# A change to a kernel

A Trainium2 kernel in raw Bass. Each change is traced through the code before it is run; then its result is given, and at the end why.

## The inputs

From the reference program:

~~~python
D_MODEL = 2048
BATCH = 1
SEQ = 256
DEPTH = 1
CHUNK = 64
Q_BLOCK = 128
FOX_HEADS = 8
FOX_HEAD_DIM = 128
FOX_WIDTH = FOX_HEADS * FOX_HEAD_DIM
HG_HEADS = 8
HG_KEY_DIM = 128
HG_VAL_DIM = 128
HG_KW = HG_HEADS * HG_KEY_DIM
HG_VW = HG_HEADS * HG_VAL_DIM
PEER_HEADS = 8
PEER_NKEYS = 128
PEER_EXPERTS = PEER_NKEYS * PEER_NKEYS
PEER_DKEY = 256
PEER_HALF = PEER_DKEY // 2
PEER_TOPK = 16
PEER_TOK_BLOCK = 128
EPS = 1e-6
SPLIT_SIZES = (FOX_WIDTH, FOX_WIDTH, FOX_WIDTH, FOX_HEADS,
               HG_KW, HG_KW, HG_VW, HG_VW,
               D_MODEL, D_MODEL)
N_IN = sum(SPLIT_SIZES)
kernel_name = "fox_hgrn2_peer_gated_hybrid"
_drawn_inputs = setup_inputs
def setup_inputs(seed: int = 0) -> dict:
    key = jax.random.key(seed)
    ks = jax.random.split(key, 16)
    f32 = jnp.float32
    nrm = lambda k, shape, s: (jax.random.normal(k, shape, f32) * s)
    return {
        "x": nrm(ks[0], (BATCH, SEQ, D_MODEL), 1.0),
        "norm1_g": 1.0 + nrm(ks[1], (DEPTH, D_MODEL), 0.02),
        "w_in": nrm(ks[2], (DEPTH, D_MODEL, N_IN), D_MODEL ** -0.5),
        "fox_f_bias": 2.0 + nrm(ks[3], (DEPTH, FOX_HEADS), 0.1),
        "hg_lb_logits": nrm(ks[4], (DEPTH + 1, HG_KW), 0.1),
        "hg_norm_g": 1.0 + nrm(ks[5], (DEPTH, HG_VW), 0.02),
        "w_a_up": nrm(ks[6], (DEPTH, FOX_WIDTH, D_MODEL), FOX_WIDTH ** -0.5),
        "w_b_up": nrm(ks[7], (DEPTH, HG_VW, D_MODEL), HG_VW ** -0.5),
        "w_o": nrm(ks[8], (DEPTH, D_MODEL, D_MODEL), D_MODEL ** -0.5),
        "norm2_g": 1.0 + nrm(ks[9], (DEPTH, D_MODEL), 0.02),
        "peer_wq": nrm(ks[10], (DEPTH, D_MODEL, PEER_HEADS * PEER_DKEY), D_MODEL ** -0.5),
        "peer_keys": nrm(ks[11], (DEPTH, PEER_HEADS, 2, PEER_NKEYS, PEER_HALF), PEER_HALF ** -0.5),
        "peer_u": nrm(ks[12], (DEPTH, PEER_EXPERTS, D_MODEL), D_MODEL ** -0.5),
        "peer_v": nrm(ks[13], (DEPTH, PEER_EXPERTS, D_MODEL), (PEER_HEADS * PEER_TOPK) ** -0.5),
        "norm_f_g": 1.0 + nrm(ks[14], (D_MODEL,), 0.02),
    }
def setup_inputs(seed=0):
    import zlib
    import numpy as np
    out = dict(_drawn_inputs(seed))
    spreads = {}
    factors = {'norm1_g': 4.518,
     'fox_f_bias': 3.882,
     'hg_lb_logits': 8.0,
     'hg_norm_g': 21.357,
     'norm2_g': 64.0,
     'norm_f_g': 7.763}
    for name, (base, spread) in spreads.items():
        noise = np.random.default_rng([zlib.crc32(name.encode()), seed]).standard_normal(out[name].shape)
        drawn = base * np.exp(spread * noise) if base else spread * noise
        out[name] = __import__('jax').numpy.asarray(drawn.astype(out[name].dtype))
    for name, factor in factors.items():
        out[name] = (out[name] * factor).astype(out[name].dtype)
    return out
~~~

## The kernel

This version passes the check below. Parts that the changes do not touch are left out, as marked.

~~~python
import numpy as np
import concourse.bass as bass
from concourse import mybir
from contextlib import ExitStack
P = 128
S = 256
NT = S // P
D = 2048
KD = D // P
H = 8
HW = H * P
GW = 512
# ... lines 13 to 15 left out
TOPK = 16
NSEL = H * TOPK
# ... lines 18 to 25 left out
def units_of(g):
    narrow = G_AUP <= g < G_GB or (G_GB <= g < G_WO and (g - G_GB) % 2)
    return (HW if narrow else D) // P // UK
UNIT0 = [sum(units_of(i) for i in range(g)) for g in range(G_END + 1)]
LEVELS = 8
MASKED = LEVELS - 1
SLOTS = 8
# ... lines 33 to 40 stand in the diff
VHALF = (slice(0, 768), slice(768, DW))
# ... lines 42 to 55 stand in the diff
    uses = [("vectors", 0)] + [(f"h{n}", n % 2) for n in range(4)]
    for lv in range(MASKED):
# ... lines 58 to 60 left out
    for pair in range(4):
# ... lines 62 to 70 left out
def use_number(name):
    half, count = half_of(name), 0
    for other, h in USES:
        count += h == half
# ... lines 75 to 98 stand in the diff
class Chain:
    def __init__(self, engine, sem):
        self.engine, self.sem, self.n, self.turn = engine, sem, 0, 0
    def link(self, instruction):
        self.n += 1
        instruction.then_inc(self.sem, 1)
        self.engine.wait_ge(self.sem, self.n + self.turn)
# ... lines 106 to 110 left out
def build(nc, x, norm1_g, w_in, fox_f_bias, hg_lb_logits, hg_norm_g, w_a_up, w_b_up, w_o, norm2_g,
          peer_wq, peer_keys, peer_u, v_gather, v_dense, norm_f_g, out):
    fp32, u32, f32r = mybir.dt.float32, mybir.dt.uint32, mybir.dt.float32r
    ALU, ACT, AX = mybir.AluOpType, mybir.ActivationFunctionType, mybir.AxisListType
# ... lines 115 to 125 left out
    with ctx:
        def sb(name, shape, dt=fp32):
            return ctx.enter_context(nc.sbuf_tensor(name, shape, dt))
        def sem(name):
            return ctx.enter_context(nc.semaphore(name))
        ident = sb("ident", [P, P])
# ... lines 132 to 134 left out
        wff = sb("wff", [P, KD, H])
# ... lines 136 to 142 left out
        gsum = sb("gsum", [P, 2, H])
# ... lines 144 to 146 left out
        def at(name, kib, shape, dt=fp32):
            return nc.alloc_sbuf_tensor_at(name, [P, *shape], dt, offset=arena_at + int(kib * 1024))
        X = at("X", 0, [NT, D])
# ... lines 150 to 154 left out
        slots = [at(f"slots{j}", kib, [D]) for j, kib in enumerate(ROW_AT)]
# ... lines 156 to 158 left out
        N1 = at("N1", 112, [NT, D])
# ... lines 160 to 162 left out
        h2T_lo = at("h2T_lo", 128, [KD, S], f32r)
        ya_hi = at("ya_hi", 128, [H, S], f32r)
        ya_lo = at("ya_lo", 136, [H, S], f32r)
        V1 = at("V1", 144, [NT * HW])
        T1 = at("T1", 152, [16 * S])
# ... lines 168 to 181 stand in the diff
            lo, room[0] = room[0], room[0] + int(np.prod(shape)) * 4
            assert room[0] <= 16 * 1024
            return nc.alloc_sbuf_tensor_at(name, [P, *shape], dt, offset=arena_at + 96 * 1024 + lo)
        hid_sum = fox_mask[:, :].rearrange("p (t k) -> p t k", t=NT)
# ... lines 186 to 192 stand in the diff
            assert spot[0] <= 12 * 1024
# ... lines 194 to 200 stand in the diff
        o_hg = Z1[:, 0:8 * S].rearrange("p (t f) -> p t f", t=NT)
        hg_v, hg_gate = N1[:, :, 0:HW], N1[:, :, HW:D]
        fqT = Z2[:, 0:8 * S].rearrange("p (h s) -> p h s", h=H)
        fkT = Z2[:, 8 * S:16 * S].rearrange("p (h s) -> p h s", h=H)
        pqT = T2[:, D:2 * D].rearrange("p (a u s) -> p a u s", a=2, s=S)
# ... lines 206 to 223 left out
        iota_p = ff_room[:, S:S + P]
        acc = ctx.enter_context(nc.psum_tensor("acc", [P, 2, 2 * GW], fp32))
        scr = ctx.enter_context(nc.psum_tensor("scr", [P, 2, 2 * GW], fp32))
        vbank = scr[:, 1, 0:GW]
        iota_ps, iota16_ps = vbank[:, 0:P], vbank[:, P:P + TOPK]
# ... lines 229 to 234 stand in the diff
        hi_ready, lo_ready = sem("hi_ready"), sem("lo_ready")
# ... lines 236 to 259 left out
        h_used = sem("h_used")
        shifted, gate_exp, expert_ready = sem("shifted"), sem("gate_exp"), sem("expert_ready")
        granted, granted_w = sem("granted"), sem("granted_w")
# ... lines 263 to 268 stand in the diff
            sem("a_one"), sem("a_dist"), [sem("a_ready0"), sem("a_ready1_pool"), sem("a_ready1_dve"), sem("a_ready1_act")], sem("b_hot_ready"), sem("hot_used"), sem("scattered"))
        start_landed = [sem(f"start_landed{j}") for j in range(CRING)]
# ... lines 271 to 277 left out
        def _(sp):
            sp.dma_start(vec[:, :], hg_lb_logits.rearrange("l (h p) -> (l h) p", p=P)).then_inc(vec_in, 16)
            for t in (1, 0):
                sp.dma_start(X[:, t, :], x_d[:, t, :]).then_inc(x_in[t], 16)
            sp.dma_start(gain1, norm1_g.partition_broadcast(P).rearrange("q l f -> q (l f)")).then_inc(gain1_in, 16)
            def load(src, cols, m, u, wait=True):
# ... lines 284 to 294 left out
            sp.dma_start(wff[:, :, :], w_in_d[:, :, COL_FF:COL_FF + H]).then_inc(small_in, 16)
            sp.dma_start(ff_bias[:, :], fox_f_bias.rearrange("l h -> h l")).then_inc(small_in, 16)
# ... lines 297 to 302 left out
            with sp.Fori(0, 4) as i:
                for m in range(units_of(G_GB)):
                    load(w_in_d, ds(COL_GB + i * GW, GW), m, UNIT0[G_GB] + m + 6 * i)
                for m in range(units_of(G_GB + 1)):
                    load(w_b_d, ds(i * GW, GW), m, UNIT0[G_GB + 1] + m + 6 * i)
            load_loop(G_WO, 4, w_o_d, 0)
# ... lines 309 to 317 stand in the diff
            for n in range(RAWS, BLOCKS):
                sp.wait_ge(v_ready, 2 * (n - RAWS) + 2)
                sp.sem_inc(granted_w, 1)
                load_v(n)
            for n in range(2 * NT):
                t, cols = n // 2, slice(n % 2 * D // 2, (n % 2 + 1) * D // 2)
                sp.wait_ge(y_ready, n + 1)
                sp.dma_start(out_d[:, t, cols], X[:, t, cols]).then_inc(out_done, 16)
            sp.wait_ge(out_done, 16 * 2 * NT)
        @block.gpsimd
        def _(pool):
# ... lines 329 to 358 left out
            for lv in range(LEVELS):
# ... lines 360 to 362 left out
                e_lo, e_up = halves(level[lv % 2], size)
# ... lines 364 to 376 left out
            pool.wait_ge(merged_split, 4)
# ... lines 378 to 385 stand in the diff
                    pool.wait_ge(group_done, G_END)
                if uses_before(q, j):
# ... lines 388 to 421 stand in the diff
                pool.sem_inc(granted, 1)
                pool.indirect_dma_start(starts[s % CRING][:, :], None, v_gather[:, :],
                                        bass.IndirectOffsetOnAxis(ap=expert[:, s // NSEL, s % NSEL:s % NSEL + 1], axis=0)
                                        ).then_inc(start_landed[s % CRING], 16)
        @block.scalar
        def _(act):
            a = nc.scalar
            def hi(g, m, i=0, per=0):
# ... lines 430 to 433 left out
                a.activation(w_hi[:, m % 2, :, :], raw[:, m % 2, :, :], ACT.Copy).then_inc(hi_ready, 1)
# ... lines 435 to 584 left out
            for t in range(NT):
                a.activation(N1[:, t, :], N1[:, t, :], ACT.Copy, scale=stat[:, 3, t:t + 1]).then_inc(h2_ready, 1)
            hi(G_WQ + 1, 2)
            hi(G_WQ + 1, 3)
# ... lines 589 to 634 stand in the diff
                last.then_inc(a_dist, 1)
# ... lines 636 to 681 stand in the diff
                act.wait_ge(v_landed[n % RAWS], 16 * (n // RAWS + 1))
                if n >= 2:
                    act.wait_ge(v_used, 2 * (n - 2) + 2)
# ... lines 685 to 691 stand in the diff
                act.wait_ge(squared, 1 + 4 * NT + n + 1)
# ... lines 693 to 695 left out
        def _(dve):
# ... lines 697 to 699 left out
            for free in (*acc_free, gb_used):
                dve.sem_inc(free, 1)
            for free in (hot_used, scattered):
                dve.sem_inc(free, 2)
# ... lines 704 to 757 left out
            def copy_group(g, to):
                dve.wait_ge(group_done, g + 1)
                src = acc[:, g % 2, :]
                if len(to.shape) == 3:
                    src = src.rearrange("p (t n) -> p t n", t=NT)
# ... lines 763 to 828 left out
            def place(lv):
# ... lines 830 to 837 left out
                for side in range(2):
                    half = scratch(f"{stem}{'ab'[side]}")
                    to = attn[:, side * H:(side + 1) * H, :]
# ... lines 841 to 1084 left out
            def select_part(t, pair, part):
                us, hs = slice(4 * pair, 4 * pair + 4), slice(2 * pair, 2 * pair + 2)
                ks = slice(2 * pair * TOPK, 2 * (pair + 1) * TOPK)
# ... lines 1088 to 1126 left out
                if part == 7:
# ... lines 1128 to 1130 left out
                    v.tensor_copy(expert[:, t, ks], flat).then_inc(expert_ready, 1)
# ... lines 1132 to 1134 left out
            def copy_q(n):
                copy_group(G_WQ + n, T2[:, D + n % 2 * 2 * GW:D + (n % 2 + 1) * 2 * GW])
                copied(G_WQ + n)
                dve.sem_inc(q_copied, 1)
            def copy_scores(n):
                half = scratch(f"score{n}")
                for t in range(NT):
                    link(v.tensor_scalar(scores[t][:, 4 * n:4 * n + 4, :],
                                         scr[:, half, t * GW:(t + 1) * GW].rearrange("p (u n) -> p u n", n=P),
                                         stat[:, 3, t:t + 1], None, ALU.mult))
# ... lines 1145 to 1154 stand in the diff
                                       ).then_inc(row_used[j], 1)
            lo(G_WQ + 1, 0)
# ... lines 1157 to 1186 left out
            copy_q(3)
            later_part(0)
# ... lines 1189 to 1201 stand in the diff
                    token = slice(n * SC + c, n * SC + c + 1)
# ... lines 1203 to 1241 stand in the diff
                        dot(q)
                    if q % FOUR == 1:
                        for n in parts(i):
# ... lines 1245 to 1273 stand in the diff
                dve.wait_ge(start_landed[s % CRING], 16 * (s // CRING + 1))
                if s:
                    dve.wait_ge(x_added, s)
                v.scalar_tensor_tensor(out=X[:, t, 0:CW], in0=starts[s % CRING][:, :], scalar=weight[:, t, k:k + 1],
                                       in1=X[:, t, 0:CW], op0=ALU.mult, op1=ALU.add).then_inc(x_added, 1)
            low_e(0)
            for n in range(BLOCKS):
                dve.wait_ge(v_hi_ready, n + 1)
                for c, cols in enumerate(VHALF):
                    if n:
                        dve.wait_ge(v_used, 2 * (n - 1) + c + 1)
                    v.tensor_tensor(v_lo[:, cols], v_raw[n % RAWS][:, cols], v_hi[:, n % 2, cols].bitcast(fp32),
                                    ALU.subtract).then_inc(v_ready, 1)
# ... lines 1287 to 1302 left out
        def _(pe):
            t_ = nc.tensor
# ... lines 1305 to 1310 left out
            def transposed_unit(g, m, src, i=0, per=0):
# ... lines 1312 to 1316 left out
                for k in range(UK):
                    kk = m * UK + k
                    for f in range(FB):
                        to, cols = acc[:, g % 2, f * S:(f + 1) * S], slice(f * P, (f + 1) * P)
# ... lines 1321 to 1327 left out
            def natural_unit(g, m, src, i=0, per=0):
# ... lines 1329 to 1333 left out
                for k in range(UK):
                    kk = m * UK + k
                    for t in range(NT):
                        to, cols = acc[:, g % 2, t * GW:(t + 1) * GW], slice(t * P, (t + 1) * P)
# ... lines 1338 to 1354 left out
            def transpose_norm(name, n):
                half = enter(name)
                for k in range(4):
                    for t in range(NT):
                        at0 = k * S + t * P
# ... lines 1360 to 1398 left out
            to = scr[0:H, half, 0:S]
# ... lines 1400 to 1418 left out
            def hg_output(t):
                half = enter(f"o{t}")
                for h in range(H):
                    to, cols = scr[:, half, h * P:(h + 1) * P], slice(h * P, (h + 1) * P)
# ... lines 1423 to 1431 left out
            def logits(pair):
                half = enter(f"qk{pair}")
                for b in range(2):
                    h = 2 * pair + b
                    for t in range(NT):
                        at0, width = b * GW + (0, P)[t], (t + 1) * P
                        to = scr[:, half, at0:at0 + width]
# ... lines 1439 to 1540 left out
            def turn_ij(t):
                if t:
                    pe.wait_ge(gateT_ready, t)
                pe.wait_ge(expert_ready, 4 * t + 4)
# ... lines 1545 to 1581 stand in the diff
                e_cols = slice(n % 2 * P, (n % 2 + 1) * P)
                for c in range(2):
                    pe.wait_ge(v_ready, 2 * n + c + 1)
                    for t in range(NT):
                        flat = (acc, scr)[t][:, :, :].rearrange("p a n -> p (a n)")
                        eh, el = e_hi[:, n // 2 % 2, t, e_cols], e_lo[:, n // 2 % 2, t, e_cols]
                        for at0, end in VPIECES[c]:
                            to, cols = flat[:, at0:end], slice(at0, end)
# ... lines 1590 to 1614 left out
~~~

## The check

Each version is built for the chip and then run in the instruction-level simulator with its race detector on. The run must end, and the outputs must be finite and agree with the reference within bounds. A version can fail by a data race, a semaphore race, a deadlock, NaN or inf, wrong values, a read of memory that it has not written, or a refusal by the build. The simulator fills memory that was never written with NaN and refuses most reads of bytes that still belong to an earlier tile. The race detector takes semaphore waits and drains, with what follows from them, as order. Queue order serves between TensorE's matmuls and transposes, except in the row-tile case below; on another engine it does not order a compute instruction's write after an earlier compute instruction's read, whatever the distance. It also counts as data races, when nothing orders them, two engines on one PSUM bank and 32-partition quadrant, reads included; two matmuls from different row tiles of one tiling mode into one bank and quadrant; and two Pool instructions in which different Q7 cores both read or both write the same 16 partitions, the cores being counted from each operand's start partition. A wait on an engine's compute instruction covers its earlier compute instructions. Most reads of SBUF or PSUM bytes last written under another tensor's name are refused, padding included.

## Change 1, to the kernel above

~~~diff
--- before.py
+++ after.py
@@ -33,8 +33,12 @@
 GATHERS = NT * NSEL
 FOUR = 4
 GROUPS = GATHERS // FOUR
-ROW_AT = (24, 152, 32, 40, 48, 56, 64, 72, 80, 88)
-LAST_TEN = 124
+ROW_AT = (24, 152, 32, 40, 48, 56, 64, 72, 80, 88, 112, 160, 188)
+FIRST_TEN, LAST_TEN = 10, 124
+LAST_EIGHT = 204
+LATE_ROWS = (6, 7, 8, 11, 12, 9, 10)
+PHASES = (0, NSEL, NSEL + NSEL // 2, GATHERS)
+HALF = P // 2
 SC = 4
 CW = 640
 DW = D - CW
@@ -42,14 +46,17 @@
 VPIECES = (((0, 512), (512, 768)), ((768, 1024), (1024, DW)))
 BLOCKS = P
 BATCHES = P // SC
+SCATTERS = NT * BATCHES
+IN_GATHERS = SCATTERS - BATCHES // 2
 CRING = 5
 RAWS = 3
 PIECES = 4
-SPREAD_FROM, SPREAD_TWICE = 35, 57
+SPREAD_FROM, SPREAD_TWICE = 35, 43
 IJ_GROUP = 45
 ACT_WEIGHTS = SPREAD_TWICE - SPREAD_FROM
-AHEAD_FROM = 47
-PLACES = 8
+AHEAD_FROM, AHEAD = 60, 2
+PLACE_AT = (109.5, 184, 160, 162, 164, 166, 188, 190, 192, 194)
+PLACES = len(PLACE_AT)
 NEG = -1.0e30
 TANH_A, TANH_B = 0.7978845608028654, 0.044715
 def scratch_uses():
@@ -75,24 +82,32 @@
         if other == name:
             return count
 def on_pool(q):
-    return q % FOUR == FOUR - 1 and FOUR <= q < GATHERS - 1
+    return q % FOUR == FOUR - 1 and FOUR <= q < GATHERS - 1 and q != NSEL - 1
+def phase_of(q):
+    return (q >= PHASES[1]) + (q >= PHASES[2])
 def buffer_of(q):
     if q < FOUR:
         return q
     if q < LAST_TEN:
-        return (q - FOUR) % len(ROW_AT)
-    return 2 + (q - LAST_TEN) % SLOTS
+        return (q - FOUR) % FIRST_TEN
+    if q < LAST_EIGHT:
+        return 2 + (q - LAST_TEN) % SLOTS
+    return LATE_ROWS[(q - LAST_EIGHT) % len(LATE_ROWS)]
 def uses_before(q, j):
     return sum(buffer_of(p) == j for p in range(q))
 def spread(g):
-    twice = 2 * max(0, g - SPREAD_TWICE)
-    first = max(0, min(g, SPREAD_TWICE) - SPREAD_FROM) + twice
-    return range(min(BATCHES, first), min(BATCHES, first + (g >= SPREAD_FROM) + (g >= SPREAD_TWICE)))
+    def until(g):
+        late = GROUPS - SPREAD_TWICE
+        return (max(0, min(g, SPREAD_TWICE) - SPREAD_FROM)
+                + max(0, g - SPREAD_TWICE) * (IN_GATHERS - SPREAD_TWICE + SPREAD_FROM) // late)
+    return range(until(g), until(g + 1))
+def weighted_first(n):
+    return n < IN_GATHERS and (n < ACT_WEIGHTS or n % 2 == 0)
 def parts(g):
     first = 3 + g + (g + 3) // 4
     return range(min(56, first), min(56, first + 1 + (g % 4 == 0)))
 def maker(n):
-    return "dve" if n % PLACES == 7 else "act" if n % PLACES == 3 else "pool"
+    return "act" if n < AHEAD or n == 12 else "dve" if n == 9 else "pool"
 def halves(a, size):
     blocks = a.rearrange("p (n u h) -> p n u h", u=2, h=size // 2)
     return blocks[:, :, 0, :], blocks[:, :, 1, :]
@@ -168,14 +183,13 @@
         T2 = at("T2", 168, [16 * S])
         A2 = at("A2", 184, [3 * HW])
         masks = at("masks", 196, [LEVELS, P])
-        weight_of1 = at("weight_of1", 32, [P, P])
-        weight_of = [[at(f"weight_of0_{q}", kib, [P // PIECES, P]) for q, kib in enumerate((16, 128, 144, 168))],
-                     [weight_of1[:, q * P // PIECES:(q + 1) * P // PIECES, :] for q in range(PIECES)]]
+        weight_of0 = [at(f"weight_of0_{q}", kib, [P // PIECES, P]) for q, kib in enumerate((16, 128, 144, 168))]
+        weight_of1 = at("weight_of1", 32, [2, P, HALF])
         v_raw = [at(f"v_raw{n}", kib, [DW]) for n, kib in enumerate((112, 117.5, 105))]
         v_hi, v_lo = at("v_hi", 184, [2, DW], f32r), at("v_lo", 160, [DW], f32r)
         e_hi, e_lo = at("e_hi", 97, [2, NT, 2 * P], f32r), at("e_lo", 101, [2, NT, 2 * P], f32r)
         gain_f = at("gain_f", 16, [D])
-        starts = [at(f"starts{n}", kib, [CW]) for n, kib in enumerate((123, 125.5, 195, 197.5, 165.5))]
+        starts = [at(f"starts{n}", kib, [CW]) for n, kib in enumerate((123, 125.5, 197.5, 195, 165.5))]
         ff_room = at("ff_room", 200, [2 * KB])
         room = [0]
         def carve(name, *shape, dt=fp32):
@@ -186,7 +200,7 @@
         weight, gate, hid = carve("weight", NT, NSEL), carve("gate", NSEL), carve("hid", 2, NSEL)
         ijT, gateT = carve("ijT", NT, 2, P), carve("gateT", NT, P)
         hot_a, hot_b = carve("hot_a", 2, SC, P), carve("hot_b", 2, SC, P)
-        hot_a1 = [at(f"hot_a1_{n}", kib, [SC, P]) for n, kib in enumerate((160, 162, 164, 166, 184, 188, 190, 192))]
+        hot_a1 = [at(f"hot_a1_{n}", kib, [SC, P]) for n, kib in enumerate(PLACE_AT)]
         spot = [0]
         def spare(name, *shape, dt=fp32):
             lo, spot[0] = spot[0], spot[0] + int(np.prod(shape)) * 4
@@ -194,7 +208,8 @@
             return nc.alloc_sbuf_tensor_at(name, [P, *shape], dt, offset=arena_at + 184 * 1024 + lo)
         topv, topf, topi = spare("topv", 16, TOPK), spare("topf", 16, TOPK), spare("topi", 16, TOPK, dt=u32)
         best = spare("best", NT, NSEL)
-        expert = at("expert", 200, [NT, NSEL], u32)
+        expert, expert_twice = at("expert", 200, [NT, NSEL], u32), at("expert_twice", 201.5, [2, HALF], u32)
+        turned = wff[:, :, :].rearrange("p k h -> p (k h)")
         bpos, bposf, rest = spare("bpos", 3, NSEL, dt=u32), spare("bposf", 3, NSEL), spare("rest", 2 * P)
         ij = spare("ij", NT, 2, NSEL)
         q_hg, k_hg = Z1[:, 0:8 * S], Z1[:, 8 * S:16 * S]
@@ -229,6 +244,7 @@
         topf_ps = vbank[:, 144:208].rearrange("p (h c k) -> p h c k", h=2, c=2)
         top_second = vbank[:, 208:240].rearrange("p (h k) -> p h k", h=2)
         bpos_ps = vbank[:, 240:304].bitcast(u32).rearrange("p (c m) -> p c m", c=2)
+        hid_ps = scr[:, 0, 2 * P:3 * P]
         ij_ps, expert_ps = vbank[:, 304:336], vbank[:, 336:368]
         x_in, gain1_in, vec_in, small_in = [sem("x_in0"), sem("x_in1")], sem("gain1_in"), sem("vec_in"), sem("small_in")
         raw_landed = [sem("raw_landed0"), sem("raw_landed1")]
@@ -263,6 +279,7 @@
         row_landed = [sem(f"row_landed{j}") for j in range(len(ROW_AT))]
         row_used = [sem(f"row_used{j}") for j in range(len(ROW_AT))]
         h2_rows, product_ready = sem("h2_rows"), sem("product_ready")
+        experts_in, rows_in, hid_landed = [sem(f"experts_in{p}") for p in range(4)], sem("rows_in"), sem("hid_landed")
         tanh_in, tanh_ready, weight_ready = sem("tanh_in"), sem("tanh_ready"), sem("weight_ready")
         ij_landed, ij_ready, gate_landed, gateT_ready = sem("ij_landed"), sem("ij_ready"), sem("gate_landed"), sem("gateT_ready")
         a_one, a_dist, a_ready, b_hot_ready, hot_used, scattered = (
@@ -309,9 +326,26 @@
             load_loop(G_WQ, 4, wq_d, 0)
             def load_v(n):
                 sp.dma_start(v_raw[n % RAWS][:, :], v_dense[:, n, :]).then_inc(v_landed[n % RAWS], 16)
+            def double_experts(pair):
+                sp.wait_ge(expert_ready, 4 + pair + 1)
+                ks = slice(2 * pair * TOPK, 2 * (pair + 1) * TOPK)
+                cs = slice(pair * TOPK, (pair + 1) * TOPK)
+                for u in range(2):
+                    for r in range(2):
+                        sp.dma_start(expert_twice[r * HALF:(r + 1) * HALF, u, cs].rearrange("p (h k) -> p h k", h=2),
+                                     expert[u * HALF:(u + 1) * HALF, 1, ks].rearrange(
+                                         "p (h r k) -> p h r k", h=2, r=2)[:, :, r, :]).then_inc(experts_in[pair], 16)
+            double_experts(0)
+            double_experts(1)
+            sp.wait_ge(product_ready, sum(map(on_pool, range(NSEL))))
+            for r in range(2):
+                sp.dma_start(N1[r * HALF:(r + 1) * HALF, 0, :], N1[0:HALF, 1, :]).then_inc(rows_in, 16)
+            sp.wait_ge(rows_in, 32)
+            sp.dma_start(N1[0:HALF, 1, :], N1[HALF:P, 1, :]).then_inc(rows_in, 16)
+            double_experts(2)
+            double_experts(3)
             sp.wait_ge(h_used, 1)
             load_v(0)
-            sp.wait_ge(h_used, 2)
             load_v(1)
             sp.wait_ge(scattered, 2 + NT * P // SC)
             load_v(2)
@@ -378,8 +412,15 @@
             pool.dma_start(gain2, norm2_g.partition_broadcast(P).rearrange("q l f -> q (l f)")).then_inc(gain2_in, 16)
             def gather(q):
                 t, k, j = q // NSEL, q % NSEL, buffer_of(q)
-                if k % (2 * TOPK) == 0:
+                index = expert_twice[:, k // HALF, k % HALF:k % HALF + 1] if t else expert[:, 0, k:k + 1]
+                if t == 0 and k % (2 * TOPK) == 0:
                     pool.wait_ge(expert_ready, q // (2 * TOPK) + 1)
+                if t and k < HALF and k % TOPK == 0:
+                    pool.wait_ge(experts_in[k // TOPK], 64)
+                if j == 10 and not uses_before(q, j):
+                    pool.wait_ge(product_ready, sum(map(on_pool, range(PHASES[2]))))
+                if j == 12 and not uses_before(q, j):
+                    pool.wait_ge(ij_ready, NT)
                 if q == 0:
                     pool.wait_ge(group_done, G_WQ)
                 if q == 2 * FOUR:
@@ -388,34 +429,40 @@
                     pool.wait_ge(row_used[j], uses_before(q, j))
                 pool.sem_inc(granted, 1)
                 pool.indirect_dma_start(slots[j][:, :], None, u_rows,
-                                        bass.IndirectOffsetOnAxis(ap=expert[:, t, k:k + 1], axis=0)
+                                        bass.IndirectOffsetOnAxis(ap=index, axis=0)
                                         ).then_inc(row_landed[j], 16)
             def product(q):
                 j = buffer_of(q)
                 pool.wait_ge(row_landed[j], 16 * (uses_before(q, j) + 1))
-                g.tensor_tensor(slots[j][:, :], slots[j][:, :], N1[:, q // NSEL, :], ALU.mult).then_inc(product_ready, 1)
+                if q >= NSEL:
+                    pool.wait_ge(rows_in, (32, 48)[phase_of(q) - 1])
+                g.tensor_tensor(slots[j][:, :], slots[j][:, :], N1[:, phase_of(q) // 2, :], ALU.mult
+                                ).then_inc(product_ready, 1)
             pool.wait_ge(h2_ready, NT)
             for n in range(GROUPS):
                 for q in range(FOUR * n, FOUR * n + FOUR):
                     gather(q)
                 if on_pool(FOUR * n - 1):
                     product(FOUR * n - 1)
-            pool.wait_ge(ij_ready, 2)
-            for n in range(PLACES, BATCHES):
+            for j in (11, 12):
+                pool.wait_ge(row_used[j], uses_before(GATHERS, j))
+            for n in range(AHEAD, BATCHES // 2):
                 if maker(n) == "pool":
-                    pool.wait_ge(hot_used, 2 + BATCHES + n - PLACES + 1)
+                    if n >= PLACES:
+                        pool.wait_ge(hot_used, 2 + IN_GATHERS + n - PLACES + 1)
                     pool.sem_inc(granted, 1)
                     for c in range(SC):
-                        last = g.tensor_scalar(hot_a1[n % PLACES][:, c, :], iota_p, ijT[:, 1, 0, n * SC + c:n * SC + c + 1],
+                        token = HALF + n * SC + c
+                        last = g.tensor_scalar(hot_a1[n % PLACES][:, c, :], iota_p, ijT[:, 1, 0, token:token + 1],
                                                None, ALU.is_equal)
                     last.then_inc(a_ready[1], 1)
-            pool.wait_ge(h_used, 2)
+            pool.wait_ge(h_used, 1)
             for s in range(NT * NSEL):
                 if s == NSEL:
                     pool.wait_ge(v_used, 2 * P // PIECES)
                     pool.dma_start(gain_f[:, :], norm_f_g.rearrange("(l f) -> l f", l=1).partition_broadcast(P)
                                    .rearrange("q l f -> q (l f)")).then_inc(gain_f_in, 16)
-                if s == CRING - 1:
+                if s == CRING - 2:
                     pool.wait_ge(scattered, 2 + NT * P // SC)
                 if s >= CRING:
                     pool.wait_ge(x_added, s - CRING + 1)
@@ -589,46 +636,47 @@
             with act.Fori(0, 2) as i:
                 for m in range(4):
                     hi(G_WQ + 2, m, i, 4)
-            def rows_to_psum(t):
+            def rows_to_psum(phase):
                 act.wait_ge(h2_ready, NT)
-                if t:
-                    for q in range(NSEL - SLOTS, NSEL):
+                if phase:
+                    act.wait_ge(rows_in, (32, 48)[phase - 1])
+                    for q in range(PHASES[phase] - SLOTS, PHASES[phase]):
                         if not on_pool(q):
                             act.wait_ge(row_used[buffer_of(q)], uses_before(q + 1, buffer_of(q)))
                 for half in range(2):
-                    if t == 0:
+                    if phase == 0:
                         act.wait_ge(acc_free[half], 1 + G_END // 2)
-                    a.activation(acc[:, half, :], N1[:, t, half * 2 * GW:(half + 1) * 2 * GW], ACT.Copy
+                    a.activation(acc[:, half, :], N1[:, phase // 2, half * 2 * GW:(half + 1) * 2 * GW], ACT.Copy
                                  ).then_inc(h2_rows, 1)
             def sum_product(q):
                 act.wait_ge(product_ready, sum(map(on_pool, range(q + 1))))
                 row = slots[buffer_of(q)][:, :]
                 a.activation(row, row, ACT.Copy, accum_out=hid_sum[:, q // NSEL, q % NSEL:q % NSEL + 1]
                              ).then_inc(row_used[buffer_of(q)], 1)
-            def weight_curves(t):
-                act.wait_ge(shifted, t + 1)
-                a.activation(gate[:, :], gate[:, :], ACT.Exp).then_inc(gate_exp, 1)
-                act.wait_ge(tanh_in, t + 1)
+            def weight_curves(w):
+                if w < NT:
+                    act.wait_ge(shifted, w + 1)
+                    a.activation(gate[:, :], gate[:, :], ACT.Exp).then_inc(gate_exp, 1)
+                act.wait_ge(tanh_in, w + 1)
                 a.activation(hid[:, 0, :], hid[:, 0, :], ACT.Tanh).then_inc(tanh_ready, 1)
-            def scatter_out(t, n):
-                act.wait_ge(hot_used, 2 + t * BATCHES + n + 1)
-                src = scr[:, n % 2, SC * P:2 * SC * P].rearrange("p (s a) -> p s a", a=P)
-                tokens = slice(n * SC, (n + 1) * SC)
-                if t:
-                    a.activation(weight_of1[:, :, tokens].rearrange("p a s -> p s a"), src, ACT.Copy
+            def scatter_out(m):
+                act.wait_ge(hot_used, 2 + m + 1)
+                src = scr[:, m % 2, SC * P:2 * SC * P].rearrange("p (s a) -> p s a", a=P)
+                if m >= BATCHES:
+                    if m == BATCHES:
+                        for j in range(2, 6):
+                            act.wait_ge(row_used[j], uses_before(GATHERS, j))
+                    u, at0 = divmod((m - BATCHES) * SC, HALF)
+                    a.activation(weight_of1[:, u, :, at0:at0 + SC].rearrange("p a s -> p s a"), src, ACT.Copy
                                  ).then_inc(scattered, 1)
                     return
                 for q in range(PIECES):
                     w = P // PIECES
-                    to = weight_of[t][q][:, :, tokens].rearrange("p a s -> p s a")
+                    to = weight_of0[q][:, :, m * SC:(m + 1) * SC].rearrange("p a s -> p s a")
                     last = a.activation(to, src[:, :, q * w:(q + 1) * w], ACT.Copy)
                 last.then_inc(scattered, 1)
-            def hot_first(t, n):
-                if t == 0:
-                    act.wait_ge(hot_used, 1 + n)
-                elif n >= PLACES:
-                    act.wait_ge(hot_used, 2 + BATCHES + n - PLACES + 1)
-                to = hot_a1[n % PLACES][:, :, :] if t else hot_a[:, n % 2, :, :]
+            def one_hots(to, m, last_ready):
+                t, n = divmod(m, BATCHES)
                 for c in range(SC):
                     last = a.activation(to[:, c, :], iota_p, ACT.Abs, scale=-1.0,
                                         bias=ijT[:, t, 0, n * SC + c:n * SC + c + 1])
@@ -636,46 +684,60 @@
                 made[0] += 1
                 act.wait_ge(a_dist, made[0])
                 last = a.activation(to, to, ACT.Relu, scale=-1.0, bias=1.0)
-                if t == 0 and n < ACT_WEIGHTS:
+                if weighted_first(m):
                     last.then_inc(a_one, 1)
-                    act.wait_ge(a_one, n + 1)
+                    weighed[0] += 1
+                    act.wait_ge(a_one, weighed[0])
                     for c in range(SC):
                         last = a.activation(to[:, c, :], to[:, c, :], ACT.Copy,
-                                            scale=gateT[:, 0, n * SC + c:n * SC + c + 1])
-                last.then_inc(a_ready[3 if t else 0], 1)
-            made = [0]
+                                            scale=gateT[:, t, n * SC + c:n * SC + c + 1])
+                last.then_inc(last_ready, 1)
+            def hot_first(m):
+                if m == BATCHES:
+                    act.wait_ge(gateT_ready, 2)
+                act.wait_ge(hot_used, 1 + m)
+                one_hots(hot_a[:, m % 2, :, :], m, a_ready[0])
+            def hot_late(n):
+                if n >= PLACES:
+                    act.wait_ge(hot_used, 2 + IN_GATHERS + n - PLACES + 1)
+                one_hots(hot_a1[n % PLACES][:, :, :], IN_GATHERS + n, a_ready[3])
+            made, weighed = [0], [0]
             rows_to_psum(0)
             for i in range(GROUPS):
                 if i == GROUPS // 2 - 1:
                     rows_to_psum(1)
+                if i == PHASES[2] // FOUR:
+                    rows_to_psum(2)
                 if on_pool(FOUR * i + FOUR - 1):
                     sum_product(FOUR * i + FOUR - 1)
-                if i == GROUPS // 2 + 1:
-                    weight_curves(0)
+                for w in range(NT):
+                    if i == PHASES[w + 1] // FOUR + 1:
+                        weight_curves(w)
                 if i == SPREAD_FROM:
                     act.wait_ge(gateT_ready, 1)
-                    hot_first(0, 0)
-                for n in spread(i):
-                    if n + 1 < BATCHES:
-                        hot_first(0, n + 1)
-                    scatter_out(0, n)
+                    hot_first(0)
+                for m in spread(i):
+                    if m + 1 < IN_GATHERS:
+                        hot_first(m + 1)
+                    scatter_out(m)
                 if i == AHEAD_FROM:
                     act.wait_ge(ij_ready, 2)
-                if AHEAD_FROM <= i < AHEAD_FROM + PLACES:
-                    hot_first(1, i - AHEAD_FROM)
-            weight_curves(1)
-            for n in range(BATCHES):
-                if n + 6 < BATCHES and n + 6 >= PLACES and maker(n + 6) == "act":
-                    hot_first(1, n + 6)
-                scatter_out(1, n)
+                if AHEAD_FROM <= i < AHEAD_FROM + AHEAD:
+                    hot_late(i - AHEAD_FROM)
+            weight_curves(2)
+            for n in range(BATCHES // 2):
+                if AHEAD <= n + 4 < BATCHES // 2 and maker(n + 4) == "act":
+                    hot_late(n + 4)
+                scatter_out(IN_GATHERS + n)
             act.wait_ge(scattered, 2 + NT * P // SC)
             def high_e(pair):
                 if pair >= 2:
                     act.wait_ge(v_used, 4 * pair - 4)
                 q, at0 = 2 * pair // (P // PIECES), 2 * pair % (P // PIECES)
-                for t in range(NT):
-                    last = a.activation(e_hi[:, pair % 2, t, :],
-                                        weight_of[t][q][:, at0:at0 + 2, :].rearrange("p a s -> p (a s)"), ACT.Copy)
+                a.activation(e_hi[:, pair % 2, 0, :],
+                             weight_of0[q][:, at0:at0 + 2, :].rearrange("p a s -> p (a s)"), ACT.Copy)
+                last = a.activation(e_hi[:, pair % 2, 1, :].rearrange("p (a u s) -> p u a s", a=2, u=2),
+                                    weight_of1[:, :, 2 * pair:2 * pair + 2, :], ACT.Copy)
                 last.then_inc(e_hi_ready, 1)
             high_e(0)
             for n in range(BLOCKS):
@@ -685,7 +747,7 @@
                 a.activation(v_hi[:, n % 2, :], v_raw[n % RAWS][:, :], ACT.Copy).then_inc(v_hi_ready, 1)
                 if n % 2 and n + 1 < BLOCKS:
                     high_e((n + 1) // 2)
-            junk = weight_of[1][0][:, :, :].rearrange("p a s -> p (a s)")[:, 0:D]
+            junk = weight_of1[:, 0, :, :].rearrange("p a s -> p (a s)")[:, 0:D]
             for n in range(NT):
                 act.wait_ge(y_summed, n + 1)
                 a.activation(junk, X[:, n, :], ACT.Square, accum_out=stat[:, 0, n:n + 1]).then_inc(squared, 1)
@@ -1145,10 +1207,14 @@
                 dve.sem_inc(scr_free[half], 1)
             def dot(q):
                 t, k, j = q // NSEL, q % NSEL, buffer_of(q)
-                row = N1[:, t, :]
-                if q >= FOUR and k >= 2:
-                    dve.wait_ge(h2_rows, 2 * t + 2)
+                phase = phase_of(q)
+                if q >= FOUR and q - PHASES[phase] >= 2:
+                    dve.wait_ge(h2_rows, 2 * phase + 2)
                     row = acc[:, :, :].rearrange("p a n -> p (a n)")
+                else:
+                    if phase:
+                        dve.wait_ge(rows_in, (32, 48)[phase - 1])
+                    row = N1[:, phase // 2, :]
                 dve.wait_ge(row_landed[j], 16 * (uses_before(q, j) + 1))
                 v.scalar_tensor_tensor(out=slots[j][:, :], in0=slots[j][:, :], scalar=1.0, in1=row,
                                        op0=ALU.mult, op1=ALU.mult, accum_out=hid_sum[:, t, k:k + 1]
@@ -1189,13 +1255,16 @@
             later_part(1)
             copy_scores(3)
             v.tensor_copy(iota_ps, iota_p)
+            v.tensor_copy(turned[:, 0:HALF], ident[:, HALF:P])
+            v.tensor_copy(turned[:, HALF:P], ident[:, 0:HALF])
             link(v.tensor_copy(iota16_ps, iota16[:, :]))
             later_part(2)
-            def hot_second(t, n):
-                dve.wait_ge(hot_used, t * BATCHES + 1 + n)
-                if t == 0 and n < ACT_WEIGHTS:
+            def hot_second(m):
+                t, n = divmod(m, BATCHES)
+                dve.wait_ge(hot_used, 1 + m)
+                if weighted_first(m):
                     v.tensor_tensor(hot_b[:, n % 2, :, :], iota_ps.unsqueeze(1).to_broadcast([P, SC, P]),
-                                    ijT[:, 0, 1, n * SC:(n + 1) * SC].unsqueeze(2).to_broadcast([P, SC, P]),
+                                    ijT[:, t, 1, n * SC:(n + 1) * SC].unsqueeze(2).to_broadcast([P, SC, P]),
                                     ALU.is_equal).then_inc(b_hot_ready, 1)
                     return
                 for c in range(SC):
@@ -1203,39 +1272,49 @@
                     last = v.tensor_scalar(hot_b[:, n % 2, c, :], iota_ps, ijT[:, t, 1, token], gateT[:, t, token],
                                            ALU.is_equal, ALU.mult)
                 last.then_inc(b_hot_ready, 1)
-            def hot_first(n):
-                dve.wait_ge(hot_used, 2 + BATCHES + n - PLACES + 1)
+            def hot_late(n):
+                if n >= PLACES:
+                    dve.wait_ge(hot_used, 2 + IN_GATHERS + n - PLACES + 1)
+                tokens = slice(HALF + n * SC, HALF + (n + 1) * SC)
                 v.tensor_tensor(hot_a1[n % PLACES][:, :, :], iota_ps.unsqueeze(1).to_broadcast([P, SC, P]),
-                                ijT[:, 1, 0, n * SC:(n + 1) * SC].unsqueeze(2).to_broadcast([P, SC, P]),
+                                ijT[:, 1, 0, tokens].unsqueeze(2).to_broadcast([P, SC, P]),
                                 ALU.is_equal).then_inc(a_ready[2], 1)
-            def weights(t):
+            def weights(w):
+                t = min(w, 1)
                 for j in range(len(ROW_AT)):
-                    dve.wait_ge(row_used[j], uses_before((t + 1) * NSEL, j))
-                g3 = gate[:, :].rearrange("p (h k) -> p h k", h=H)
-                b3 = best[:, t, :].rearrange("p (h k) -> p h k", h=H)
-                v.tensor_tensor(g3, b3, b3[:, :, 0:1].to_broadcast([P, H, TOPK]), ALU.subtract).then_inc(shifted, 1)
-                dve.wait_ge(gate_exp, t + 1)
-                link(v.tensor_reduce(gsum[:, 0, :], g3, AX.X, ALU.add))
-                link(v.reciprocal(gsum[:, 1, :], gsum[:, 0, :]))
-                link(v.tensor_tensor(g3, g3, gsum[:, 1, :].unsqueeze(2).to_broadcast([P, H, TOPK]), ALU.mult))
-                z, w = hid_sum[:, t, :], hid[:, 0, :]
-                link(v.tensor_tensor(w, z, z, ALU.mult))
-                link(v.tensor_scalar(w, w, TANH_A * TANH_B, TANH_A, ALU.mult, ALU.add))
-                v.tensor_tensor(w, w, z, ALU.mult).then_inc(tanh_in, 1)
-                dve.wait_ge(tanh_ready, t + 1)
-                link(v.scalar_tensor_tensor(out=hid[:, 1, :], in0=w, scalar=1.0, in1=z, op0=ALU.add, op1=ALU.mult))
+                    if uses_before(PHASES[w + 1], j):
+                        dve.wait_ge(row_used[j], uses_before(PHASES[w + 1], j))
+                if w < NT:
+                    g3 = gate[:, :].rearrange("p (h k) -> p h k", h=H)
+                    b3 = best[:, t, :].rearrange("p (h k) -> p h k", h=H)
+                    v.tensor_tensor(g3, b3, b3[:, :, 0:1].to_broadcast([P, H, TOPK]), ALU.subtract).then_inc(shifted, 1)
+                    dve.wait_ge(gate_exp, w + 1)
+                    link(v.tensor_reduce(gsum[:, 0, :], g3, AX.X, ALU.add))
+                    link(v.reciprocal(gsum[:, 1, :], gsum[:, 0, :]))
+                    link(v.tensor_tensor(g3, g3, gsum[:, 1, :].unsqueeze(2).to_broadcast([P, H, TOPK]), ALU.mult))
+                z, h = hid_sum[:, 0, :], hid[:, 0, :]
+                if w:
+                    dve.wait_ge(hid_landed, w)
+                    z = hid[:, 1, :]
+                    link(v.tensor_copy(z, hid_ps))
+                link(v.tensor_tensor(h, z, z, ALU.mult))
+                link(v.tensor_scalar(h, h, TANH_A * TANH_B, TANH_A, ALU.mult, ALU.add))
+                v.tensor_tensor(h, h, z, ALU.mult).then_inc(tanh_in, 1)
+                dve.wait_ge(tanh_ready, w + 1)
+                link(v.scalar_tensor_tensor(out=hid[:, 1, :], in0=h, scalar=1.0, in1=z, op0=ALU.add, op1=ALU.mult))
                 v.scalar_tensor_tensor(out=weight[:, t, :], in0=hid[:, 1, :], scalar=0.5, in1=gate[:, :],
                                        op0=ALU.mult, op1=ALU.mult).then_inc(weight_ready, 1)
-                dve.wait_ge(weight_ready, t + 1)
+                dve.wait_ge(weight_ready, w + 1)
             def copy_ij(t):
                 dve.wait_ge(ij_landed, t + 1)
                 v.tensor_copy(ijT[:, t, :, :], scr[:, 0, 0:2 * P].rearrange("p (c s) -> p c s", c=2)
                               ).then_inc(ij_ready, 1)
                 dve.wait_ge(ij_ready, t + 1)
-            def copy_gate(t):
-                dve.wait_ge(gate_landed, t + 1)
-                v.tensor_copy(gateT[:, t, :], scr[:, 0, 0:P]).then_inc(gateT_ready, 1)
-                dve.wait_ge(gateT_ready, t + 1)
+            def copy_gate(w):
+                dve.wait_ge(gate_landed, w + 1)
+                tokens = slice(HALF if w == 2 else 0, P)
+                v.tensor_copy(gateT[:, min(w, 1), tokens], scr[:, 0, tokens]).then_inc(gateT_ready, 1)
+                dve.wait_ge(gateT_ready, w + 1)
             for i in range(GROUPS):
                 for q in range(FOUR * i, FOUR * i + FOUR):
                     if q >= FOUR and not on_pool(q):
@@ -1245,29 +1324,33 @@
                             later_part(n)
                 if i == GROUPS // 2 - 1:
                     copy_ij(0)
-                if i == GROUPS // 2 + 1:
-                    weights(0)
-                    dve.sem_inc(h_used, 1)
-                if i == GROUPS // 2 + 2:
-                    copy_gate(0)
+                for w in range(NT):
+                    if i == PHASES[w + 1] // FOUR + 1:
+                        weights(w)
+                    if i == PHASES[w + 1] // FOUR + 2:
+                        copy_gate(w)
                 if i == IJ_GROUP:
                     copy_ij(1)
-                for n in spread(i):
-                    hot_second(0, n)
-            weights(1)
+                for m in spread(i):
+                    hot_second(m)
+            weights(2)
             dve.sem_inc(h_used, 1)
-            copy_gate(1)
-            for n in range(BATCHES):
-                if n + 6 < BATCHES and n + 6 >= PLACES and maker(n + 6) == "dve":
-                    hot_first(n + 6)
-                hot_second(1, n)
+            copy_gate(2)
+            for n in range(BATCHES // 2):
+                if n + 4 < BATCHES // 2 and maker(n + 4) == "dve":
+                    hot_late(n + 4)
+                hot_second(IN_GATHERS + n)
             def low_e(pair):
                 dve.wait_ge(e_hi_ready, pair + 1)
                 q, at0 = 2 * pair // (P // PIECES), 2 * pair % (P // PIECES)
-                for t in range(NT):
-                    last = v.tensor_tensor(e_lo[:, pair % 2, t, :],
-                                           weight_of[t][q][:, at0:at0 + 2, :].rearrange("p a s -> p (a s)"),
-                                           e_hi[:, pair % 2, t, :].bitcast(fp32), ALU.subtract)
+                v.tensor_tensor(e_lo[:, pair % 2, 0, :],
+                                weight_of0[q][:, at0:at0 + 2, :].rearrange("p a s -> p (a s)"),
+                                e_hi[:, pair % 2, 0, :].bitcast(fp32), ALU.subtract)
+                blocks = "p (a u s) -> p u a s"
+                last = v.tensor_tensor(e_lo[:, pair % 2, 1, :].rearrange(blocks, a=2, u=2),
+                                       weight_of1[:, :, 2 * pair:2 * pair + 2, :],
+                                       e_hi[:, pair % 2, 1, :].bitcast(fp32).rearrange(blocks, a=2, u=2),
+                                       ALU.subtract)
                 last.then_inc(e_ready, 1)
             def add_start(s):
                 t, k = s // NSEL, s % NSEL
@@ -1545,37 +1628,54 @@
                 for c in range(2):
                     last = t_.transpose(scr[:, 0, c * P:(c + 1) * P], ij[:, t, c, :], ident[:, :])
                 last.then_inc(ij_landed, 1)
-            def turn_gate(t):
-                pe.wait_ge(ij_ready, t + 1)
-                pe.wait_ge(weight_ready, t + 1)
-                t_.transpose(scr[:, 0, 0:P], weight[:, t, :], ident[:, :]).then_inc(gate_landed, 1)
-            def scatter(t, n):
-                pe.wait_ge(scattered, t * BATCHES + 1 + n)
-                if t == 0:
-                    pe.wait_ge(a_ready[0], n + 1)
-                elif n < PLACES:
-                    pe.wait_ge(a_ready[3], n + 1)
+            def turn_gate(w):
+                pe.wait_ge(ij_ready, min(w, 1) + 1)
+                pe.wait_ge(weight_ready, w + 1)
+                t_.transpose(scr[:, 0, 0:P], weight[:, min(w, 1), :], ident[:, :]).then_inc(gate_landed, 1)
+            def fold_hid(w):
+                pe.wait_ge(ij_ready, NT)
+                pe.wait_ge(gateT_ready, w)
+                for j in range(len(ROW_AT)):
+                    if uses_before(PHASES[w + 1], j):
+                        pe.wait_ge(row_used[j], uses_before(PHASES[w + 1], j))
+                for r in range(2):
+                    rows = slice(r * HALF, (r + 1) * HALF)
+                    to = hid_ps.rearrange("p (h r k) -> p h r k", h=H, r=2)[:, :, r, :]
+                    for u in range(w):
+                        last = t_.matmul(to, (ident if u == r else turned)[rows, :],
+                                         hid_sum[rows, 1, u * HALF:(u + 1) * HALF].rearrange("p (h k) -> p h k", h=H),
+                                         start=u == 0, stop=u == w - 1)
+                last.then_inc(hid_landed, 1)
+            def scatter(m):
+                pe.wait_ge(scattered, 1 + m)
+                n = m - IN_GATHERS
+                if m < IN_GATHERS:
+                    pe.wait_ge(a_ready[0], m + 1)
                 else:
                     by = maker(n)
-                    earlier = sum(maker(m) == by for m in range(PLACES, n + 1))
-                    pe.wait_ge(a_ready[("pool", "dve", "act").index(by) + 1], earlier + (PLACES if by == "act" else 0))
-                pe.wait_ge(b_hot_ready, t * BATCHES + 1 + n)
+                    pe.wait_ge(a_ready[("pool", "dve", "act").index(by) + 1],
+                               sum(maker(e) == by for e in range(n + 1)))
+                pe.wait_ge(b_hot_ready, 1 + m)
                 for c in range(SC):
-                    last = t_.matmul(scr[:, n % 2, (SC + c) * P:(SC + c + 1) * P], hot_b[:, n % 2, c, :],
-                                     hot_a1[n % PLACES][:, c, :] if t else hot_a[:, n % 2, c, :],
+                    last = t_.matmul(scr[:, m % 2, (SC + c) * P:(SC + c + 1) * P], hot_b[:, m % 2, c, :],
+                                     hot_a[:, m % 2, c, :] if m < IN_GATHERS else hot_a1[n % PLACES][:, c, :],
                                      start=True, stop=True)
                 last.then_inc(hot_used, 1)
             pe.wait_ge(scr_free[0], use_number("score2"))
             pe.wait_ge(scr_free[1], use_number("score3"))
             turn_ij(0)
             turn_gate(0)
-            for n in range(BATCHES):
-                if n == spread(IJ_GROUP)[0]:
+            for m in range(IN_GATHERS):
+                if m == spread(IJ_GROUP)[0]:
                     turn_ij(1)
-                scatter(0, n)
-            turn_gate(1)
-            for n in range(BATCHES):
-                scatter(1, n)
+                if m == spread(PHASES[2] // FOUR + 1)[0]:
+                    fold_hid(1)
+                    turn_gate(1)
+                scatter(m)
+            fold_hid(2)
+            turn_gate(2)
+            for m in range(IN_GATHERS, SCATTERS):
+                scatter(m)
             pe.wait_ge(scattered, 2 + NT * P // SC)
             for n in range(BLOCKS):
                 pe.wait_ge(e_ready, n // 2 + 1)
~~~

### Trace

1. The hunks, in order.
- Constants: three new row slots at 112, 160 and 188 KiB, `PHASES = (0, 128, 192, 256)`, `IN_GATHERS = 48`, `ACT_WEIGHTS = 8`, ten `PLACE_AT` places.
- `on_pool` drops q = 127; `buffer_of`, `spread` and `maker` get new schedules.
- `weight_of1` becomes `[2, P, HALF]` at 32 KiB; two `starts` offsets swap.
- New names: `expert_twice` at 201.5 KiB, `turned` (a view of `wff`), `hid_ps = scr[:, 0, 256:384]`.
- New semaphores: `experts_in`, `rows_in`, `hid_landed`.
- SP: `double_experts`, three DMAs inside `N1`, one `h_used` wait removed.
- Pool: new index source, new gather waits, late one-hots.
- ACT and DVE: three phases, `scatter_out(m)`, `weights(w)`, `copy_gate(w)`, the writes of `turned`.
- PE: new `fold_hid`, renumbered `scatter`.

2. Space. `expert` fills 200 to 201 KiB, `iota_p = ff_room[:, 256:384]` fills 201 to 201.5, and `expert_twice` is 512 bytes, 201.5 to 202. The printed carves are 1 + 0.5 + 1 + 2 + 1 + 4 + 4 = 13.5 KiB from 96, ending at 109.5, where place 0 begins. The spares `topv`, `topf`, `topi` take 184 to 187 and `best` 187 to 188, so slot 12 (188 to 196) and place 1 (184 to 186) both leave `best` alone.

3. `double_experts`. `ks` is 32 wide, so `(h r k)` gives k = 8; `cs` is 16 wide, `(h k)` gives k = 8. Shapes are `[64, 2, 8]` on both sides. Four DMAs of 16 go to each `experts_in[pair]`, and Pool waits for the full 64 at k = 0, 16, 32, 48. Those four waits cover both u, so k ≥ 64 needs no more. One semaphore per pair leaves no partial count.

4. The `N1` DMAs. Do they overwrite `N1[:, 0]` under a reader? SP waits for `product_ready` 30 (q = 7 to 123), all phase 0 products. DVE reads `N1[:, 0]` in phase 0 only for q < 4, and `expert_ready` 6 comes from later DVE work. ACT's `rows_to_psum(0)` precedes `sum_product(7)`, whose `row_used` a later gather waits for, ahead of product 123. The third DMA writes `N1[0:64, 1]`, which the first two read; `sp.wait_ge(rows_in, 32)` stands between, and it also keeps 32 unambiguous. Phase 1 reads tokens 0 to 63 doubled from `N1[:, 0]`, phase 2 tokens 64 to 127 doubled from `N1[:, 1]` after 48.

5. New slots. Slot 10 lies on `N1[:, 0]`, first used at q = 204 + 6 = 210. `pool.wait_ge(product_ready, sum(map(on_pool, range(PHASES[2]))))` covers Pool's readers. The dots of q = 128, 129 and `rows_to_psum(1)` are covered by `row_used` waits on later DVE and ACT instructions. Slot 12, first at q = 208, lies over `ij` and waits `ij_ready` 2, which follows the transposes of `turn_ij(1)`. Slot 11 (q = 207) lies in `T1`, whose last users are in lines left out.

6. The schedule. `until(43) = 8`, `until(45) = 8 + 80 // 21 = 11`, `until(48) = 17`, `until(49) = 19`, `until(56) = 32`, `until(64) = 48 = IN_GATHERS`. So `turn_ij(1)` stands before `scatter(11)` and `fold_hid(1)` before `scatter(19)`. Can PE and DVE block each other there? DVE's `weights(1)` at i = 49 waits `hid_landed` 1. PE must first pass `scatter(18)`, needing `b_hot_ready` 19 and `a_ready[0]` 19; `hot_second(18)` and `hot_first(18)` are both issued at i = 48. `fold_hid(1)` needs `ij_ready` 2 (i = 45), `gateT_ready` 1 (i = 34) and rows below 192, the last being `sum_product(191)` at i = 47. Every wait is met from earlier trips, so PE reaches the fold. When `expert_ready` reaches 6 to 8 is set in `later_part`, which is left out.

7. `fold_hid` operands. `turned` is written by two DVE copies before the loop, under the name `wff`, all 128 columns; `ij_ready` comes from a later DVE instruction and covers them. For w = 1, u = 0 only: r = 0 uses `ident[0:64, :]` with `hid_sum[0:64, 1, 0:64]`, r = 1 uses `turned[64:128, :]` with `hid_sum[64:128, 1, 0:64]`. Row 64 + i of `turned` has its one in column i, so the value lands on partition i, at column (h, r, k), which undoes the split of step 3. Both operands start on the same partition, and 64 is among the tile positions that the Trainium skill, "TensorE: Matmul & The Clock Gate", allows. The second `start` clears the bank's bits after the r = 0 group has ended, so the data stand.

8. `fold_hid` bank use. Against other engines: `hid_ps` is columns 256 to 384 of `scr[:, 0]`, the first bank; scatters use columns 512 to 1024 and `vbank` is `scr[:, 1]`. DVE's reads of this bank are closed by `pe.wait_ge(ij_ready, NT)` and `pe.wait_ge(gateT_ready, w)`; its copy of `hid_ps` waits `hid_landed`, and `turn_gate(1)` waits `weight_ready` 2.
Within PE: are the two r trips ordered? The r = 0 matmul contracts partitions 0 to 63, the r = 1 matmul partitions 64 to 127. Both are 64 rows by 128 columns, one tiling mode, two row tiles. Both outputs are views of `hid_ps` on all 128 partitions, so bank and all four quadrants are shared. The only increment is `last.then_inc(hid_landed, 1)` after the loop, and the loop holds no wait or drain. The Trainium skill, "PSUM — Partial Sum Buffer", states that different row tiles may not access one bank at the same time, that software has to synchronise them, and that disjoint columns do not help. The check excludes row tiles from queue order and counts this pair as a data race. It occurs in `fold_hid(1)` and again in `fold_hid(2)`, on every schedule.

9. Remaining places. `scatter_out(32)` at i = 56 writes `weight_of1[:, 0]`, 32 to 64 KiB, slots 2 to 5, after waiting for all their uses, the last below q = 204. The u = 1 half (slots 6 to 9) starts at m = 48, behind `fold_hid(2)`, which waits for every row. `hot_first(32)` waits `gateT_ready` 2, given at i = 50. Pool's late places at 160 to 168 and 188 to 196 wait `row_used` of slots 11 and 12. `h_used` is now raised once, after `weights(2)`, and SP and Pool both wait for 1. `starts[3]` at 195 overlaps place 9 (194 to 196) and is first filled at s = 3, matching `s == CRING - 2`. Makers: ACT 0, 1, 12; DVE 9; Pool the rest, with counts in `scatter` taken from n = 0.

10. Weighing. The printed lines show no illegal operand, no cycle of waits and no unordered access before group 49. The first fault is the pair of matmuls in `fold_hid(1)`, row tiles 0 and 64 writing one bank of `scr` with nothing between them; it is certain whenever the run gets there, and step 6 shows that it does. All later places close. The version is expected to fail with a data race of the PSUM bank kind.

Verdict before the run: it fails with a data race (chance of passing: 6 in 100).

### Result

The version failed with a data race.

~~~text
PsumBankConflict: PSUM bank conflict (core 0): PE WRITE(scr) and the earlier PE WRITE(scr) both use PSUM bank 4, partitions 0-31, and nothing orders them: the earlier instruction is PE instruction #6061 and engine PE is only synchronized with PE instructions through #6052. PSUM collision: two Tensor Engine matmuls from different row tiles (stationary operands at SBUF partitions 0 and 64, tiling mode 64x128) write the same PSUM bank quadrant (partitions 0-127 and 0-127) without ordering. The PE array runs different row tiles of one tiling mode concurrently; on trn2 this is NRT error 1004 (PSUM_COLLISION) at 4 or more fp32 columns per matmul and silently wrong sums at 1-2 columns.
Prior Instruction I-15653 :  PE Matmult wait:S[row_used9]>=20 out=[dt.float32@scr_set+256:[[2048, 128], [16, 8], [1, 8]]] in=[dt.float32@fox_mask_set+128:[[256, 64], [1, 64]], dt.float32@ident_set:[[128, 64], [1, 128]]] start_tensor_calc=True stop_tensor_calc=True tile_size=(64, 128) tile_position=(0, 0) 
Current Instruction I-15654 :  PE Matmult out=[dt.float32@scr_set+264:[[2048, 128], [16, 8], [1, 8]]] in=[dt.float32@fox_mask_set+16512:[[256, 64], [1, 64]], dt.float32@wff_set+8192:[[128, 64], [1, 128]]] start_tensor_calc=True stop_tensor_calc=True tile_size=(64, 128) tile_position=(64, 0)  update:S[hid_landed]++1
~~~

## Trying a fix

Step 8 found this fault. The message's PE instructions I-15653 and I-15654 are the r = 0 and r = 1 matmuls of `fold_hid(1)`, at tile positions (0, 0) and (64, 0), both writing bank 4 of `scr`. PE must wait for the first row tile's completion before issuing the second.

~~~diff
--- before.py
+++ after.py
@@ -1295,5 +1295,5 @@
                 z, h = hid_sum[:, 0, :], hid[:, 0, :]
                 if w:
-                    dve.wait_ge(hid_landed, w)
+                    dve.wait_ge(hid_landed, 2 * w)
                     z = hid[:, 1, :]
                     link(v.tensor_copy(z, hid_ps))
@@ -1646,5 +1646,7 @@
                                          hid_sum[rows, 1, u * HALF:(u + 1) * HALF].rearrange("p (h k) -> p h k", h=H),
                                          start=u == 0, stop=u == w - 1)
-                last.then_inc(hid_landed, 1)
+                    last.then_inc(hid_landed, 1)
+                    if r == 0:
+                        pe.wait_ge(hid_landed, 2 * w - 1)
             def scatter(m):
                 pe.wait_ge(scattered, 1 + m)
~~~

PE now waits for `hid_landed` 1 or 3 before row tile 64 starts, and DVE waits for 2 or 4, so it reads only the finished fold. Both u matmuls of one r share a row tile. `fold_hid(2)` starts after `gateT_ready` 2, hence after DVE's earlier wait, so the counts cannot mix. The new wait is on matmuls already issued, which adds no cycle. The remaining risk is a fault after group 49, or in left-out lines, that this one hid. Chance of passing: 85 in 100.

The patched version passed the check.

The run confirms the order: `fold_hid(1)` and `fold_hid(2)` both pass the check, though the patched version was not run on a chip. The patch cures the fault, since PE waits for the r = 0 matmuls' own increment before r = 1 starts. It gives up only the overlap of the two row tiles. DVE's doubled count keeps its read behind both halves. The printed lines show no other place to mend.

## Why change 1 failed

The rule comes from the check and from the Trainium skill, "PSUM — Partial Sum Buffer": different row tiles may not access one bank at once, and software must order them. Before the change the printed scatters and transposes used all 128 partitions, so queue order served. A chip would be harmed too: each matmul writes 8 × 8 = 64 fp32 columns, and that page reports error 1004 from 4 columns up (this kernel on a chip: not run).

The trace in hindsight. Step 8 decided it: it named the two row tiles, the shared bank and quadrants, and the missing wait. The message confirms step 6, since PE reached `fold_hid(1)`, and step 7, since the build accepted tile position 64. Step 5 (last users of `T1` under slot 11) and step 6 (timing of `expert_ready` in `later_part`) rested on left-out lines; the patched version's pass closes both for the simulator. Step 9 is off in one detail: Pool's late places in slot 12 end at 194 KiB, and place 9 (194 to 196) is made by DVE, behind the `row_used` waits of `weights(2)`. The first run stopped before the repeat of the fault in `fold_hid(2)`; the patched version orders it with the same wait, at count 3.

To carry over. Where a change adds or moves matmuls that contract different partition ranges of one tile size, check whether their outputs share a PSUM bank and quadrant. If they do, look for a wait or a drain between them that covers the earlier matmul, since queue order and disjoint columns do not separate row tiles. The increment waited for may be the matmul's own or that of a later TensorE matmul or transpose.
